# A change to a kernel

A Trainium2 kernel in Tile. Each change is traced through the code before it is run; then its result is given, and at the end why.

## The inputs

From the reference program:

~~~python
D_MODEL = 1024
BATCH = 1
SEQ = 1024
DEPTH = 2
GRID_W = 64
CTX_LEN = 256
N_MOD = 6
EPS = 1e-6
ROPE_THETA = 10000.0
BLOCK = 128
CONV_DIM = 512
MLA_HEADS = 8
MLA_Q_LORA = 256
MLA_KV_LORA = 128
MLA_NOPE = 64
MLA_ROPE = 32
MLA_V = 64
SWA_HEADS = 16
SWA_KV_HEADS = 4
SWA_HEAD_DIM = 64
WINDOW = 128
N_EXPERTS = 16
EC_CAPACITY = 2
D_FF_EXPERT = 1024
AB_SPLITS = [CONV_DIM, 2 * CONV_DIM, 3 * CONV_DIM, 3 * CONV_DIM + MLA_Q_LORA, 3 * CONV_DIM + MLA_Q_LORA + MLA_KV_LORA]
AB_IN = 3 * CONV_DIM + MLA_Q_LORA + MLA_KV_LORA + MLA_ROPE
AB_OUT = CONV_DIM + MLA_HEADS * MLA_V
SWA_QKV = (SWA_HEADS + 2 * SWA_KV_HEADS) * SWA_HEAD_DIM
N_EVEN = (DEPTH + 1) // 2
N_ODD = DEPTH // 2
kernel_name = "hybrid_dit_conv_mla_swa_ecmoe"
_drawn_inputs = setup_inputs
def setup_inputs(seed: int = 0) -> dict:
    key = jax.random.key(seed)
    ks = jax.random.split(key, 32)
    nrm = jax.random.normal
    D, F, E = D_MODEL, D_FF_EXPERT, N_EXPERTS
    f32 = jnp.float32
    return {
        "x": nrm(ks[0], (BATCH, SEQ, D), f32),
        "c": nrm(ks[1], (BATCH, D), f32),
        "ctx": nrm(ks[2], (BATCH, CTX_LEN, D), f32),
        "c_ctx": nrm(ks[3], (D,), f32),
        "mod_w": nrm(ks[4], (DEPTH, D, N_MOD * D), f32) * (0.5 * D ** -0.5),
        "mod_b": nrm(ks[5], (DEPTH, N_MOD * D), f32) * 0.01,
        "norm1_g": 1.0 + 0.01 * nrm(ks[6], (DEPTH, D), f32),
        "norm2_g": 1.0 + 0.01 * nrm(ks[7], (DEPTH, D), f32),
        "ab_w_in": nrm(ks[8], (N_EVEN, D, AB_IN), f32) * D ** -0.5,
        "conv_w": nrm(ks[9], (N_EVEN, 3, CONV_DIM), f32) * 3 ** -0.5,
        "conv_b": nrm(ks[10], (N_EVEN, CONV_DIM), f32) * 0.01,
        "mla_q_norm_g": 1.0 + 0.01 * nrm(ks[11], (N_EVEN, MLA_Q_LORA), f32),
        "mla_w_uq": nrm(ks[12], (N_EVEN, MLA_Q_LORA, MLA_HEADS * (MLA_NOPE + MLA_ROPE)), f32) * MLA_Q_LORA ** -0.5,
        "mla_kv_norm_g": 1.0 + 0.01 * nrm(ks[13], (N_EVEN, MLA_KV_LORA), f32),
        "mla_w_ukv": nrm(ks[14], (N_EVEN, MLA_KV_LORA, MLA_HEADS * (MLA_NOPE + MLA_V)), f32) * MLA_KV_LORA ** -0.5,
        "ab_w_out": nrm(ks[15], (N_EVEN, AB_OUT, D), f32) * AB_OUT ** -0.5,
        "swa_w_qkv": nrm(ks[16], (N_ODD, D, SWA_QKV), f32) * D ** -0.5,
        "swa_sink": nrm(ks[17], (N_ODD, SWA_HEADS), f32) * 0.5,
        "swa_w_out": nrm(ks[18], (N_ODD, SWA_HEADS * SWA_HEAD_DIM, D), f32) * (SWA_HEADS * SWA_HEAD_DIM) ** -0.5,
        "router_w": nrm(ks[19], (DEPTH, D, E), f32) * D ** -0.5,
        "exp_w_gate": nrm(ks[20], (DEPTH, E, D, F), f32) * D ** -0.5,
        "exp_w_up": nrm(ks[21], (DEPTH, E, D, F), f32) * D ** -0.5,
        "exp_w_down": nrm(ks[22], (DEPTH, E, F, D), f32) * F ** -0.5,
        "final_g": 1.0 + 0.01 * nrm(ks[23], (D,), f32),
    }
def setup_inputs(seed=0):
    import zlib
    import numpy as np
    out = dict(_drawn_inputs(seed))
    spreads = {}
    factors = {'ctx': 8.452,
     'mod_b': 4.027,
     'norm1_g': 22.716,
     'norm2_g': 64.0,
     'conv_b': 200.0,
     'mla_q_norm_g': 200.0,
     'mla_w_uq': 10.469,
     'mla_kv_norm_g': 200.0,
     'swa_sink': 8.0,
     'final_g': 200.0,
     'c_ctx': 3.152,
     'mla_w_ukv': 3.641,
     'swa_w_qkv': 2.741,
     'swa_w_out': 2.749}
    for name, (base, spread) in spreads.items():
        noise = np.random.default_rng([zlib.crc32(name.encode()), seed]).standard_normal(out[name].shape)
        drawn = base * np.exp(spread * noise) if base else spread * noise
        out[name] = __import__('jax').numpy.asarray(drawn.astype(out[name].dtype))
    for name, factor in factors.items():
        out[name] = (out[name] * factor).astype(out[name].dtype)
    return out
~~~

## The kernel

This version passes the check below. Parts that the changes do not touch are left out, as marked.

~~~python
import numpy as np
from functools import partial
from contextlib import ExitStack, contextmanager
import concourse.bass as bass
from concourse import mybir
from concourse._compat import with_exitstack
from concourse.masks import make_identity
F32 = mybir.dt.float32
QUEUES = {mybir.EngineType.PE, mybir.EngineType.Activation, mybir.EngineType.DVE, mybir.EngineType.Pool, mybir.EngineType.SP}
F32R = mybir.dt.float32r
BF16 = mybir.dt.bfloat16
I32 = mybir.dt.int32
# ... lines 13 to 15 left out
AX = mybir.AxisListType
PSUM = bass.MemoryType.PSUM
DRAM = bass.MemoryType.DRAM
D = 1024
NX = 1024
NC = 256
NT = NX + NC
TC = NC // 128
TX = NX // 128
# ... lines 25 to 32 stand in the diff
SWA_ORDER = [
    ("vh2", 2), ("lo0", 1), ("Q", 0), ("AV1", 2), ("mx2", 1), ("S3", 1), ("Qh", 0), ("vl2", 2),
    ("mu", 3), ("V0", 1), ("e2", 1), ("mx3", 1), ("T1", 1), ("vh0", 1), ("S0", 0), ("AV2", 2),
    ("vl0", 1), ("hi1", 1), ("ee", 2), ("T2", 1), ("e3", 1), ("hi2", 1), ("mx0", 0), ("AV3", 2),
    ("e0", 0), ("lo1", 1), ("AV4", 2), ("lo2", 1), ("S1", 0), ("se", 1), ("T3", 1), ("T0", 0),
    ("ob", 2), ("sum", 2), ("N", 2), ("hi3", 1), ("hi0", 0), ("ot", 2), ("mx1", 0), ("lo3", 1),
# ... lines 39 to 80 left out
def hybrid_block_kernel(ctx, tc, A, out, dbg=None, upto=99):
    nc = tc.nc
    dbg = dbg or {}
    pe, act, dve, pool, sp = nc.tensor, nc.scalar, nc.vector, nc.gpsimd, nc.sync
    def sbuf(name, side=None):
        return tc.tile_pool(name=name, bufs=1, side=side, reuse_waits="tile")
    const = ctx.enter_context(sbuf("const"))
# ... lines 88 to 98 left out
    def bank(tag, name):
        bufs, banks = cur["tags"][tag]
        return cur["p"].tile([128, 512 * banks], F32, tag=tag, bufs=bufs, name=name)
    ident = const.tile([128, 128], F32, name="ident")
    make_identity(nc, ident)
    ones = const.tile([128, 1], F32, name="ones")
    dve.memset(ones, 1.0)
    identr = const.tile([128, 128], F32R, name="identr")
# ... lines 107 to 112 stand in the diff
        act.activation(warm, src, f, scale=0.0)
    rp = ctx.enter_context(sbuf("route"))
    router = {}
# ... lines 116 to 127 left out
    def hilo(hi, lo, src):
        act.copy(hi, src)
# ... lines 130 to 134 left out
    def rstd_steps(pool_, ss, n, dim, tag, out=None):
        v = pool_.tile([128, max(n, 4)], F32, tag=tag + "v", bufs=2, name="v")[:, :n]
        t = pool_.tile([128, max(n, 4)], F32, tag=tag + "t", bufs=2, name="t")[:, :n]
        y = pool_.tile([128, max(n, 4)], F32, tag=tag + "y", bufs=6, name="y")[:, :n]
        dve.tensor_scalar(v, ss, dim * EPS, None, op0=ALU.add)
        yield
        dve.tensor_scalar(y.bitcast(I32), v.bitcast(I32), -0.5, 1597463007.0, op0=ALU.mult, op1=ALU.add)
        yield
        c = 1.0
        for _ in range(3):
# ... lines 145 to 183 left out
    class Ring:
        def __init__(self, raws):
            self.raws, self.turn = list(raws), 0
# ... lines 187 to 191 left out
        def tile(self, shape, dtype=F32):
            p, bufs = self.raws[self.turn]
            self.turn = (self.turn + 1) % len(self.raws)
            return p.tile(shape, dtype, tag="raw", bufs=bufs, name="raw")
    class Ahead:
        def __init__(self):
            self.st = ExitStack()
            self.pool = self.st.enter_context(sbuf("pre0"))
            self.close = self.st.close
            self.yT = self.pool.tile([128, 8, 128], F32, name="yT0")
# ... lines 202 to 204 left out
        def load(self):
            self.raw = [self.read(ring.tile([128, 2, D]), c) for c in range(3)]
            self.first = [ring.tile([128, 2, D], F32R) for _ in range(2)]
            pool.tensor_copy(self.first[0], self.raw[0])
            pool.tensor_sub(self.first[1], self.raw[0], self.first[0].bitcast(F32))
# ... lines 210 to 217 left out
    class Part:
        def __init__(self, cs, l, part, pool_):
            self.cs, self.l, self.part, self.pool = cs, l, part, pool_
            self.w = {}
        def load(self, k):
            self.w[k] = ring.tile([128, 2048])
            sp.dma_start(self.w[k], A["mod_w"][self.l, k * 128:(k + 1) * 128, self.part * 2048:(self.part + 1) * 2048])
# ... lines 225 to 229 left out
        def use(self, k):
# ... lines 231 to 236 left out
        def sum(self):
            dve.tensor_add(self.mb, self.pm, self.mb)
        def store(self):
            for s in range(2):
# ... lines 241 to 248 stand in the diff
            if k == 4:
                self.mb = self.pool.tile([128, 512], F32, tag="modbr", bufs=1, name="modb")
# ... lines 251 to 263 stand in the diff
                        dve.scalar_tensor_tensor(a, w[:, i], cv, a, op0=ALU.mult, op1=ALU.add)
                    else:
                        dve.tensor_scalar(a, w[:, i], cv, None, op0=ALU.mult)
        def sum(self):
            n = 64 * len(self.ss)
            pm, mb = bank(self.tag, "pm"), self.mb
            for j in range(2 * len(self.ss)):
                pe.matmul(pm[32 * j:32 * j + 32, :], ones.to_broadcast([128, 32]),
                          self.acc[j // 2][:, j % 2 * 512:j % 2 * 512 + 512], start=True, stop=True)
            dve.tensor_add(mb[:n], pm[:n, :], mb[:n])
            for s in self.ss:
# ... lines 275 to 281 stand in the diff
        n = 0
        for load in loads[:ahead]:
            load()
        for load, use in todo:
            yield
            use()
            if load:
                n += 1
                for more in loads[n + ahead - 1:n + ahead]:
                    more()
# ... lines 292 to 298 stand in the diff
            p = bank("B", "ptr")
            for j in range(min(4, n - b)):
                pe.transpose(p[:, j * 128:(j + 1) * 128], src[:, (b + j) * 128:(b + j + 1) * 128], ident)
            outs.append(p)
        return outs
    def layer0_conv(hp, wp, cp):
        hT = [[hp.tile([128, 8, 256], F32R, name=f"hT{g}_{i}") for i in range(2)] for g in range(5)]
# ... lines 306 to 310 left out
        dve.tensor_copy(cs, csil.rearrange("p (k s) -> p k s", s=2).unsqueeze(3).to_broadcast([128, 8, 2, 16]))
        cols = hp.tile([128, 2, 2, 8], F32, name="cols0")
        ngc = hp.tile([128, 8], F32, name="ngc")
        class Group:
            def __init__(self, g):
                self.g, self.s, self.p, self.diag, self.r = g, 1 if g == 0 else 0, {}, True, None
            def load(self):
                self.x = ring.tile([128, 2, D])
                sp.dma_start(self.x, A["xin"][self.g * 256:(self.g + 1) * 256, :].rearrange("(t p) n -> p t n", p=128))
            def sq(self, i):
                if not i:
                    self.ss = cp.tile([128, 2], F32, tag="ssx", bufs=2, name="ssx")
                junk = cp.tile([128, D], F32, tag="junk", bufs=1, name="junk")
                act.activation(junk, self.x[:, i], AF.Square, accum_out=self.ss[:, i:i + 1])
            def norm(self):
                r = yield from rstd_steps(cp, self.ss, 2, D, "rx")
# ... lines 327 to 364 left out
        class Chunk:
            def __init__(self, c0, n):
                self.c0, self.n, self.raw, self.wh, self.wl = c0, n, [], [], []
            def load(self, i):
                raw = ring.tile([128, 4, self.n])
                sp.dma_start(raw, A["w_in"][i * 512:(i + 1) * 512, self.c0:self.c0 + self.n].rearrange("(k p) c -> p k c", p=128))
                self.raw += [raw[:, :2], raw[:, 2:]]
# ... lines 372 to 430 left out
        while between:
# ... lines 432 to 437 left out
        rest = modulations([Row(0, r, ss, cp, ring.tile, "C") for r, ss in ROWS], 2)
        calls = [0]
        for j in range(4):
            w = chunks[j]
            if j == 1:
                table(AF.Exp)
# ... lines 444 to 448 left out
            def proj(f, g):
                p = bank("A", "pc")[:, :256]
                for k in range(8):
                    mm3(p, w.wh[k][:, f * 128:(f + 1) * 128], w.wl[k][:, f * 128:(f + 1) * 128],
# ... lines 453 to 459 stand in the diff
                yy = y[:, yo:yo + n]
                dve.tensor_scalar(yy, z[:, zo - 1:zo - 1 + n], cw[:, j, 0:1], None, op0=ALU.mult)
                dve.scalar_tensor_tensor(yy, z[:, zo:zo + n], cw[:, j, 1:2], yy, op0=ALU.mult, op1=ALU.add)
                dve.scalar_tensor_tensor(yy, z[:, zo + 1:zo + 1 + n], cw[:, j, 2:3], yy, op0=ALU.mult, op1=ALU.add)
            def gate(g, p):
                sl = slice(g * 256, (g + 1) * 256)
                dve.scalar_tensor_tensor(y[:, sl], y[:, sl], cw[:, j, 3:4], p, op0=ALU.add, op1=ALU.mult)
            for g in range(5):
# ... lines 468 to 485 left out
                act.copy(gcs[:, sl], proj(1, g))
# ... lines 487 to 513 left out
    def latents(lp, hT, w, rest, kvT, kT, latT):
# ... lines 515 to 520 left out
        class Latent:
            def __init__(self, g):
                self.g = g
                self.ss = lp.tile([128, 4], F32, tag="ssl", bufs=2, name="ssl")
                self.p, self.q, self.lat = {}, {}, {}
# ... lines 526 to 592 left out
    def layer0_mixer():
# ... lines 594 to 596 left out
        with sbuf("l0h") as hp, sbuf("l0w") as wp:
            with sbuf("l0c") as cp, sbuf("rawx", side="right") as rx:
                ring.more([(rx, 3)] * 3)
                hT, chunk, rest = layer0_conv(hp, wp, cp)
# ... lines 601 to 611 left out
        with sbuf("l0a") as ap_, sbuf("l0t") as tp:
# ... lines 613 to 616 left out
            class Head:
                ops = {}
                def K(self, h, j, tag):
# ... lines 620 to 624 left out
                    if j in (0, 2, 4):
                        c0 = j * 256
# ... lines 627 to 727 left out
            with sbuf("l0b") as bp, psum("l0s", S=(2, 2), M=(1, 1), T=(2, 1), O=(1, 1)):
                class Pair:
                    def __init__(self, h, g):
                        self.h, self.g = h, g
                        self.mxm = bp.tile([128, 2], F32, tag="mx", bufs=4, name="mx")
                        self.sm = [bp.tile([128, 3], F32, tag="sm", bufs=8, name="sm") for _ in range(2)]
                        self.P, self.Sb, self.last, self.PT = {}, {}, {}, None
# ... lines 735 to 746 left out
                    def S(self, u, c):
                        if c == "a":
                            self.Sb[u] = bank("S", "psc")
                        c0 = 0 if c == "a" else 512
# ... lines 751 to 759 left out
                    def eM(self, u):
                        act.activation(self.probabilities(u)[:, NT - 256:], self.Mb[:, u * 256:u * 256 + 256], AF.Exp,
                                       bias=self.sm[u][:, 2:3], accum_out=self.sm[u][:, 0:1])
                    def e(self, u):
                        act.activation(self.probabilities(u)[:, :1024], self.Sb[u], AF.Exp,
                                       bias=self.sm[u][:, 2:3], accum_out=self.sm[u][:, 1:2])
                    def sum(self, u):
# ... lines 767 to 808 left out
                class Few(Pair):
                    def __init__(self, h):
                        self.h, self.g = h, 0
                        self.mxm, self.sms = [bp.tile([128, 2], F32, tag=t, bufs=2, name=t) for t in ("fmx", "fsm")]
                        self.P = bp.tile([128, 2, NC], F32, tag="fP", bufs=1, name="fP")
                        self.PT = [bp.tile([128, TC, 256], F32R, tag=f"fpt{i}", bufs=1, name=f"fpt{i}") for i in range(2)]
# ... lines 815 to 823 left out
                    def sum(self):
# ... lines 825 to 843 left out
                for step in range(steps_):
# ... lines 845 to 849 left out
                    for name, late in MLA_ORDER:
# ... lines 851 to 853 left out
                        stem, _, i = name.partition("@")
# ... lines 855 to 868 left out
    class Weights:
        def __init__(self, l, ring, split):
            self.ring, self.split = ring, split
            self.more, self.less, self.tile = ring.more, ring.less, ring.tile
            self.raw, self.ready = [], []
            self.todo = []
            for e in range(E):
                for n in range(2):
                    for c in range(2):
                        for w in ("exp_w_gate", "exp_w_up"):
                            self.todo.append(A[w][l, e, c * 512:(c + 1) * 512, n * 512:(n + 1) * 512])
                for c in range(4):
                    cs = slice(c * 256, (c + 1) * 256)
                    w = A["exp_w_down"][l, e]
                    self.todo.append(w[cs, :] if e < E - 1 else w[:, cs])
        def load(self, n=1):
            for src in self.todo[:n]:
                raw = self.tile([128, src.shape[0] // 128, src.shape[1]])
                sp.dma_start(raw, src.rearrange("(k p) f -> p k f", p=128))
                self.raw.append(raw)
            del self.todo[:n]
# ... lines 890 to 897 left out
        def convert(self, n, eng=None):
            for _ in range(n):
                self.ready.append(self.parts(self.raw.pop(0), eng))
        def get(self, eng=None):
            if not self.ready:
                if not self.raw:
                    self.load()
                self.convert(1, eng)
            return self.ready.pop(0)
    class OutWeights:
        def __init__(self, name, w_dram, bufs):
            self.st = ExitStack()
            self.pool = self.st.enter_context(sbuf(name))
            self.y_st = ExitStack()
            self.yp = self.y_st.enter_context(sbuf("owy"))
            self.y = None
            self.w_dram, self.bufs, self.raw = w_dram, bufs, []
            self.close = self.st.close
        def load(self, n):
            for c in range(len(self.raw), n):
                raw = self.pool.tile([128, 2, D], F32, tag="raw", bufs=self.bufs, name="raw")
                sp.dma_start(raw, self.w_dram[c * 256:(c + 1) * 256, :].rearrange("(k p) f -> p k f", p=128))
                self.raw.append(raw)
        def parts(self, c, W):
            self.load(c + 1)
# ... lines 923 to 928 left out
    class Out:
        def __init__(self, l, w_out, res_x, res_c, h2x_, acc_x_, W, wp, yp):
            self.yp = yp
            self.l, self.w_out, self.W, self.wp = l, w_out, W, wp
            self.src = lambda t: res_c(t) if t < TC else res_x(t - TC)
            self.acc = lambda t: (acc_c.rearrange("(t j) n -> t (j n)", j=4)[t * 128:(t + 1) * 128, :] if t < TC
                                  else acc_x_[(t - TC) * 128:(t - TC + 1) * 128, :])
# ... lines 936 to 941 stand in the diff
            self.wl.append(l_)
        def gate(self, s):
            g1 = self.wp.tile([128, D], F32, tag="g1", bufs=2 - self.l, name="g1")
            sp.dma_start(g1, mod_row(self.l, s, 2).partition_broadcast(128))
            self.mods[s] = [g1]
        def scale_load(self, s):
            self.ng = self.wp.tile([128, D], F32, tag="h2", bufs=2, name="ng2")
            load_bcast(self.ng, A["norm2_g"], self.l * D, D)
            for i, n in ((4, "A2"), (3, "B2")):
                r = self.wp.tile([128, D], F32, tag=n, name=n)
                sp.dma_start(r, mod_row(self.l, s, i).partition_broadcast(128))
                self.mods[s].append(r)
        def scale(self, s):
            A2 = self.mods[s][1]
            dve.scalar_tensor_tensor(A2, A2, 1.0, self.ng, op0=ALU.add, op1=ALU.mult)
    class OutTile:
        def __init__(self, o, t):
            self.o, self.wp, self.t, self.s, self.pp, self.pt = o, o.wp, t, 1 if t < TC else 0, {}, {}
            self.i = t if t < TC else t - TC
# ... lines 961 to 970 left out
        def hi(self):
            act.copy(self.yh, self.yT)
# ... lines 973 to 985 left out
        def xn(self, n):
            if n == 0:
                self.x = self.wp.tile([128, D], F32, tag="xn", bufs=2, name="xn")
                self.ss = self.wp.tile([128, 2], F32, tag="ss", bufs=2, name="ss")
            ns = slice(n * 512, (n + 1) * 512)
            dve.tensor_tensor(self.x[:, ns], self.pp[n], self.o.mods[self.s][0][:, ns], op=ALU.mult)
# ... lines 992 to 994 left out
        def sq(self, n):
            act.activation(self.pp[n], self.x[:, n * 512:(n + 1) * 512], AF.Square, accum_out=self.ss[:, n:n + 1])
        def norm(self):
            ss = self.wp.tile([128, 1], F32, tag="nss", bufs=2, name="nss")
            dve.tensor_add(ss, self.ss[:, 0:1], self.ss[:, 1:2])
            rstd(self.wp, ss, 1, D, "n", self.o.rr[self.s][:, self.i:self.i + 1])
        def mul(self):
            self.h = self.wp.tile([128, D], F32, tag="h2", bufs=2, name="h2")
            dve.scalar_tensor_tensor(self.h, self.x, self.o.rr[self.s][:, self.i:self.i + 1], self.o.mods[self.s][1],
                                     op0=ALU.mult, op1=ALU.mult)
        def add(self):
            dve.tensor_add(self.h, self.h, self.o.mods[self.s][2])
        def mul_add(self):
            self.h = self.wp.tile([128, D], F32, tag="h2", bufs=2, name="h2")
            act.activation(self.h, self.x, AF.Copy, scale=self.o.rr[self.s][:, self.i:self.i + 1])
            for i, op in ((1, ALU.mult), (2, ALU.add)):
                pool.tensor_tensor(self.h, self.h, self.o.mods[self.s][i], op=op)
        def store(self):
            sp.dma_start(self.o.h2(self.t), self.h)
        def T(self, b):
            self.pt[b] = bank("B", "pxT")
            for j in range(4):
                pe.transpose(self.pt[b][:, j * 128:(j + 1) * 128], self.x[:, (b * 4 + j) * 128:(b * 4 + j + 1) * 128], ident)
        def copy(self, b):
            if b == 0:
# ... lines 1020 to 1031 stand in the diff
            o = Out(l, w_out, res_x, res_c, h2x_, acc_x_, W, wp, [w_out.yp, ys.enter_context(sbuf("owy2"))] if l else [wp])
            tiles = [OutTile(o, t) for t in list(range(TC, TT)) + ([0, 1] if l == 0 else [])]
            o.first = tiles[0]
            def run(g):
                for _ in g:
                    pass
            def take(g, n):
                for _ in range(n):
                    next(g, None)
            if l:
                tiles[0].yh, tiles[0].yl = w_out.y
                tiles[0].load_x()
                o.gate(0)
                tiles[1].load_y()
            else:
                tiles[0].load_y(w_out.yT)
                w_out.last(W)
                tiles[1].load_y()
                tiles[0].load_x()
                o.gate(0)
            o.scale_load(0)
            tk = wp.tile([128, 418], F32, name="tk")
            sp.dma_start(tk, A["route"])
            o.weights(0)
            if l == 0:
                tiles[0].hi()
# ... lines 1058 to 1068 stand in the diff
                    tiles[j + 2].load_y()
                if y:
# ... lines 1071 to 1073 left out
                if z:
                    z.load_x()
                    if z.s not in o.mods:
                        o.gate(z.s)
                m0, m1 = x.M(0, range(8)), x.M(1, range(8))
                if j == 0:
                    z.hi()
                    z.lo()
                    for ks in ([0], [1], [2, 3], [4, 5], [6, 7]):
                        yield from x.M(0, ks)
                        yield from x.M(1, ks)
                    x.xn(0)
                    x.sq(0)
# ... lines 1087 to 1097 stand in the diff
                y.copy(1)
                for _ in range(5):
                    next(m0)
# ... lines 1101 to 1104 left out
                    z.hi()
                if not y.s:
# ... lines 1107 to 1112 stand in the diff
                for _ in range(9):
                    next(m1)
                    yield
                x.T(0)
# ... lines 1117 to 1124 stand in the diff
                    if x.s:
                        o.scale_load(1)
                yield from m1
            def last(y):
# ... lines 1129 to 1131 left out
                y.T(1)
                if not y.s:
# ... lines 1134 to 1139 stand in the diff
                    y.store()
            for j in range(8):
                run(steps(j))
                W.load(W.first.get(j, 0))
                if j == 6:
# ... lines 1145 to 1152 stand in the diff
            else:
                ys.close()
                w_out.y_st.close()
                W.further(3)
                rest = last(tiles[7])
# ... lines 1158 to 1175 stand in the diff
                o.scale(1)
                for y in tiles[8:]:
# ... lines 1178 to 1189 stand in the diff
                pool.dma_start(dbg["xm0"][:NC], acc_c.rearrange("(t j) n -> t (j n)", j=4))
            pool.dma_start(dbg[f"xm{l}"][NC:], acc_x_)
    def load_routers(tag, l, ss, scratch):
        rw = scratch[:, 0].rearrange("p (k e) -> p k e", e=E)
        sp.dma_start(rw, A["router_w"][l].rearrange("(k p) e -> p k e", p=128))
        cs = [(s, scratch[:, 1 + 2 * i, :24].rearrange("p (r k) -> p r k", k=8), scratch[:, 2 + 2 * i]) for i, s in enumerate(ss)]
# ... lines 1196 to 1200 left out
        for s, c, sh in cs:
            dve.scalar_tensor_tensor(c[:, 0], c[:, 0], 1.0, c[:, 1], op0=ALU.add, op1=ALU.mult)
            ra = rp.tile([128, 8, E], F32, tag="rA", bufs=2, name="rA")
            dve.tensor_tensor(ra, rw, c[:, 0].unsqueeze(2).to_broadcast([128, 8, E]), op=ALU.mult)
            dve.tensor_tensor(sh.rearrange("p (k e) -> p k e", e=E), rw, c[:, 2].unsqueeze(2).to_broadcast([128, 8, E]), op=ALU.mult)
            router[l, s] = [ra]
        yield
        for s, c, sh in cs:
            pb = bank(tag, "prb")
            pe.matmul(pb[:, :128], ones.to_broadcast([128, 128]), sh, start=True, stop=True)
# ... lines 1211 to 1237 stand in the diff
        p = bank("B", "paf")
        for j in range(TC):
            pe.transpose(p[:E, j * 128:(j + 1) * 128], aff[:, j, :], ident)
        act.copy(work[0], p[:E, :NC])
# ... lines 1242 to 1252 left out
        p = bank("B", "pidx")
        gi = rp.tile([128, E], I32, tag="cgi", name="cgi")
        gv = rp.tile([128, E], F32, tag="cgv", name="cgv")
        gg = rp.tile([128, 4], I32, tag="cgg", name="cgg")
        for j in range(4):
            js = slice(32 * j, 32 * j + 32)
            pe.matmul(p[js, :E], idf, ident[:E, :E], start=True, stop=True)
            pe.matmul(p[js, E:2 * E], val, ident[:E, :E], start=True, stop=True)
        for j in range(4):
            js = slice(32 * j, 32 * j + 32)
            dve.tensor_scalar(gi[js, :], p[js, :E], 4.0, float(j), op0=ALU.mult, op1=ALU.add)
# ... lines 1264 to 1271 stand in the diff
        pe.transpose(p[:, :128], aff.rearrange("p t e -> p (t e)"), ident)
        work = [wp.tile([128, 128], F32, tag="rwork", bufs=2, name="work") for _ in range(2)]
        act.copy(work[0], p[:, :128])
        val = wp.tile([128, 128], F32, name="rval")
        ids = wp.tile([128, 128], U32, name="rids")
        for r in range(16):
# ... lines 1278 to 1281 left out
            if r < 15:
                dve.match_replace(w2, val[:, rs8], w, -1.0)
# ... lines 1284 to 1290 stand in the diff
        (act if l else sp).dma_start(lists[l].rearrange("(p i) c -> p i c", p=128), pair)
        def backwards(a):
            return bass.AP(tensor=a.tensor, offset=a.offset + 127, ap=[list(a.ap[0]), [-1, 128]])
        m, n = val, 128
        while n > 16:
            n //= 2
            b = wp.tile([max(n, 32), 128], F32, tag="rb", bufs=2, name="rb")
# ... lines 1298 to 1319 left out
        dve.tensor_reduce(tau, c, axis=AX.X, op=ALU.min)
# ... lines 1321 to 1328 left out
        dve.reduce_sum(tc_, tm, axis=AX.X)
        yield
        cm = wp.tile([128, 128], F32, tag="rb", bufs=2, name="rcm")
# ... lines 1332 to 1346 left out
        ind = wp.tile([128, 112], F32, tag="rb", bufs=2, name="rind")
# ... lines 1348 to 1361 left out
        routed[0] = look_up
# ... lines 1363 to 1371 left out
    class Last:
        def __init__(self, idf, pick, y):
            self.idf, self.pick, (self.yh, self.yl) = idf, pick, y
# ... lines 1375 to 1397 left out
    def moe(l, h2x_, acc_x_, routed, W, gates2, extra, last, early=None, then=None, finish=None, lent=None):
        gi, gv, xgs = {}, {}, {}
        XG, XH, HH, YO = CFG[l]
        with sbuf("moe") as mp, psum("mop", A=(4, 1), B=(2, 1), C=(2, 1)):
# ... lines 1402 to 1432 left out
            mods = modulations([Row(1, r, ss, lent, W.tile, "B") for r, ss in ROWS_NEXT], 1) if l == 0 else iter(())
            with tc.manual_schedule(engines=QUEUES):
# ... lines 1435 to 1440 left out
                xT = prep(0)
                if l == 0:
                    W.convert(1)
                    cgi, cgv, cgg = route_ctx(mp, routed[1])
            for e in range(E):
                look_up(e + 5)
                gather(e + 2)
                xh, xl = xT
# ... lines 1449 to 1452 left out
                for n in range(2):
                    pg, pu = bank("A", "pg"), bank("A", "pu")
                    pcg = bank("C", "pcg")[:, :256] if l == 0 else None
                    for c in range(2):
                        gr, gh, gl = W.get()
                        ur, uh, ul = W.get()
                        for j in range(4):
# ... lines 1460 to 1463 left out
                            pe.matmul(pu, xh[:, k], uh[:, j], start=False, stop=False)
                            pe.matmul(pg, xl[:, k], gh[:, j], start=False, stop=k == 7)
# ... lines 1466 to 1472 stand in the diff
                        if e == n == 0 and late:
                            cT = prep_ctx(0)
                        while late:
# ... lines 1476 to 1488 left out
                    if l == 0:
                        csl = mp.tile([64, 256], F32, tag="csl", bufs=1, name="csl")
                        cuc = mp.tile([64, 256], F32, tag="cuc", bufs=1, name="cuc")
                        act.copy(cuc, pcg[64:128, :])
                        act.activation(csl, pcg[:64, :], AF.Silu)
                        dve.tensor_tensor(csl, csl, cuc, op=ALU.mult)
                        p = bank("B", "pct")
                        for j in range(2):
                            pe.transpose(p[:, j * 64:(j + 1) * 64], csl[:, j * 128:(j + 1) * 128], ident[:64, :64])
                        act.copy(chT[:, n * 4:n * 4 + 4, :].rearrange("p (c j) t -> p j c t", j=2),
# ... lines 1499 to 1501 left out
                if e + 1 < E:
                    xT = prep(e + 1)
                    if l == 0 and (e + 1) % 4 == 0:
                        cT = prep_ctx(e + 1)
# ... lines 1506 to 1512 stand in the diff
                    last.choose(gi[e], mp.tile([128, NX], F32, tag="xg", bufs=XG, name="tokens"))
                    break
                pd = [bank("C", "pd") for _ in range(2)]
# ... lines 1516 to 1534 left out
                pool.indirect_dma_start(out=acc_x_, out_offset=bass.IndirectOffsetOnAxis(ap=gi[e], axis=0),
                                        in_=yo, in_offset=None, compute_op=ALU.add)
# ... lines 1537 to 1568 left out
    def layer1_mixer(st1, last, load_qkv, w_qkv, cols, x_first):
        with sbuf("l1w") as wp, psum("l1p", A=(4, 1), B=(2, 1), C=(2, 1)):
# ... lines 1571 to 1580 left out
            class Tile:
                def __init__(self, t):
                    self.t, self.s, self.pp = t, 1 if t < TC else 0, {}
                    self.rows = slice((t - TC) * 128, (t - TC + 1) * 128)
                def load(self):
                    t = self.t
                    if t in x_first:
                        self.xt = x_first[t]
                    else:
                        self.xt = wp.tile([128, D], F32, tag="xt", bufs=3, name="xt")
                    if self.s:
                        pool.dma_start(self.xt, acc_c.rearrange("(t j) n -> t (j n)", j=4)[t * 128:(t + 1) * 128, :])
                    else:
                        if t not in x_first:
                            pool.dma_start(self.xt, acc_x[self.rows, :])
# ... lines 1596 to 1602 left out
                def add(self):
# ... lines 1604 to 1610 left out
                def sq(self):
                    self.xr = wp.tile([128, D], F32, tag="xr", bufs=2, name="xr")
                    self.ss = wp.tile([128, 1], F32, tag="ss", bufs=3, name="ss")
# ... lines 1614 to 1621 left out
                def parts(self):
                    for b in range(2):
                        bs = slice(b * 4, b * 4 + 4)
                        h = wp.tile([128, 4, 128], F32, tag="h", bufs=2, name="h")
                        for k in range(4):
                            act.activation(h[:, k], self.pt[b][:, k * 128:(k + 1) * 128], AF.Identity,
                                           scale=cols[:, 2 + self.s, b * 4 + k:b * 4 + k + 1],
                                           bias=cols[:, self.s, b * 4 + k:b * 4 + k + 1])
# ... lines 1630 to 1669 left out
            tiles = [Tile(t) for t in (2, 3, 4, 5, 6, 7, 8, 0, 9, 1)]
# ... lines 1671 to 1777 left out
                def __init__(self, i, kv):
                    self.i, self.kv = i, kv
                    lo_b, hi_b = max(0, i - 1), min(TX - 1, i + 1)
                    self.nl = (hi_b - lo_b + 1) * 128
                    self.nk = NC + self.nl
                    self.l0 = NC + lo_b * 128
                    self.blocks = [0, 1] + [TC + b for b in range(lo_b, hi_b + 1)]
                    self.nb = len(self.blocks)
                    self.nm, self.sm, self.se_ = [ap_.tile([128, 4], F32, tag=t, bufs=4, name=t) for t in ("nm", "sm", "se")]
                    self.Sb, self.P, self.last, self.PT = {}, {}, {}, None
# ... lines 1788 to 1906 left out
    with ExitStack() as st:
        split = st.enter_context(sbuf("split0", side="right"))
        W = Weights(0, ring, split)
        W.first = {1: 1, 2: 1, 3: 1}
        gates2, routed = [], {}
        W.gates = lambda: gates2.extend(load_gates2(0, split))
# ... lines 1913 to 1919 left out
            def tile(self, shape, dtype, tag, **_):
                return lp.tile(shape, dtype, tag={"modacc0": "lyh", "modacc1": "lyl", "modbr": "pick"}[tag], bufs=1, name=tag)
# ... lines 1922 to 1934 left out
            steps(load_routers("B", 1, (0,), scratch), 9)
# ... lines 1936 to 1947 left out
        moe(0, h2x, acc_x, routed, W, gates2, EX[0], last, early, ahead, lent=Lent())
# ... lines 1949 to 1953 left out
    with ExitStack() as st:
        ring = st.enter_context(sbuf("ring1", side="right"))
        W = Weights(1, Ring([(ring, 4)] * 4 + [(pre.pool, 4)] * 4), ring)
        W.first = {j: 2 for j in range(1, 5)}
# ... lines 1958 to 1961 left out
        W.further = further
        gates2, routed = [], {}
        W.gates = lambda: gates2.extend(load_gates2(1, ring))
# ... lines 1965 to 1971 left out
                ss = fp.tile([128, TX, 2], F32, name="ss")
# ... lines 1973 to 1980 left out
                    dve.tensor_tensor(x, last.spread(t, 0, "A"), x, op=ALU.add)
                def quarter(c, j):
                    v = xs[j][:, :, c * 256:(c + 1) * 256]
                    dve.tensor_tensor(v, last.quarter(c, j, "A").rearrange("p (t n) -> p t n", t=2), v, op=ALU.add)
# ... lines 1985 to 2088 left out
    arrays, A = {}, {}
    for name, a in _layout({k: np.asarray(v) for k, v in inputs.items()}).items():
        arrays[f"in_{name}_dram"] = a
        A[name] = nc.dram_tensor(f"in_{name}_dram", a.shape, mybir.dt.from_np(a.dtype), kind="ExternalInput").ap()
# ... lines 2093 to 2097 left out
~~~

## The check

Each version is built for the chip and then run in the instruction-level simulator with its race detector on. The run must end, and the outputs must be finite and agree with the reference within bounds. A version can fail by a data race, a semaphore race, a deadlock, NaN or inf, wrong values, a read of memory that it has not written, or a refusal by the build. The simulator fills memory that was never written with NaN and refuses most reads of bytes that still belong to an earlier tile. Tile gives a tile its slot at its first write; tiles of one tag take their slots in the order in which the code first writes them, while other ready work may be reordered; a deadlock over slots is found when the kernel is built. The race detector takes semaphore waits and drains, with what follows from them, as order. Queue order serves between TensorE's matmuls and transposes, except in the row-tile case below; on another engine it does not order a compute instruction's write after an earlier compute instruction's read, whatever the distance. It also counts as data races, when nothing orders them, two engines on one PSUM bank and 32-partition quadrant, reads included; two matmuls from different row tiles of one tiling mode into one bank and quadrant; and two Pool instructions in which different Q7 cores both read or both write the same 16 partitions, the cores being counted from each operand's start partition. A wait on an engine's compute instruction covers its earlier compute instructions. Most reads of SBUF or PSUM bytes last written under another tensor's name are refused, padding included.

## Change 1, to the kernel above

~~~diff
--- before.py
+++ after.py
@@ -25,8 +25,7 @@
 TT = NT // 128
 CFG = [(2, 2, 4, 1), (2, 1, 2, 1)]
 EX = (2, 1)
-ROWS = [(3, (0, 1)), (4, (0, 1)), (2, (0, 1))]
-ROWS_OUT = [(5, (0, 1))]
+ROWS = [(3, (0, 1)), (4, (0, 1)), (2, (0, 1)), (5, (0, 1))]
 ROWS_NEXT = [(0, (0, 1)), (1, (0, 1)), (3, (0,)), (4, (0,)), (2, (0,)), (5, (0,))]
 E = 16
 EPS = 1e-6
@@ -107,6 +106,8 @@
     act.copy(identr, ident)
     identb = const.tile([128, 128], BF16, name="identb")
     act.copy(identb, ident)
+    fold = const.tile([128, E], F32, name="fold")
+    dve.reduce_sum(fold, ident.rearrange("p (q e) -> p e q", q=4)[:, :E], axis=AX.X)
     csil = const.tile([128, 16], F32, name="csil")
     warm = const.tile([128, 1], F32, name="warm")
     def table(f, src=ones):
@@ -241,8 +242,7 @@
                 pool.dma_start(modr[self.l, s, self.part * 2048:(self.part + 1) * 2048].rearrange("(j n) -> j n", j=4),
                                self.mb[16 * s::32, :])
     class Row:
-        def __init__(self, l, r, ss, pool_, tile, tag, n=2):
-            self.n = n
+        def __init__(self, l, r, ss, pool_, tile, tag):
             self.l, self.r, self.ss, self.pool, self.tile, self.tag = l, r, ss, pool_, tile, tag
             self.w = {}
         def load(self, k):
@@ -251,13 +251,13 @@
                 for j in range(2 * len(self.ss)):
                     sp.dma_start(self.mb[32 * j:32 * j + 32, :],
                                  _ap(A["mod_b"], (self.l * 6 + self.r) * D + j % 2 * 512, [[0, 32], [1, 512]]))
-            w = self.w[k] = self.tile([128, self.n, D])
-            sp.dma_start(w, A["mod_w"][self.l, k * 128:(k + self.n) * 128, self.r * D:(self.r + 1) * D].rearrange("(k p) n -> p k n", p=128))
+            w = self.w[k] = self.tile([128, 2, D])
+            sp.dma_start(w, A["mod_w"][self.l, k * 128:(k + 2) * 128, self.r * D:(self.r + 1) * D].rearrange("(k p) n -> p k n", p=128))
         def use(self, k):
             if not k:
                 self.acc = [self.pool.tile([128, D], F32, tag=f"modacc{s}", bufs=1, name="modacc") for s in self.ss]
             w = self.w.pop(k)
-            for i in range(self.n):
+            for i in range(2):
                 for s, a in zip(self.ss, self.acc):
                     cv = csil[:, 2 * (k + i) + s:2 * (k + i) + s + 1]
                     if k + i:
@@ -275,7 +275,7 @@
                 pool.dma_start(modr[self.l, s, self.r * D:(self.r + 1) * D].rearrange("(j n) -> j n", j=2),
                                mb[64 * s:64 * s + 64:32, :])
         def units(self):
-            return [(partial(self.load, k), partial(self.use, k)) for k in range(0, 8, self.n)] + [(None, self.sum)]
+            return [(partial(self.load, k), partial(self.use, k)) for k in range(0, 8, 2)] + [(None, self.sum)]
     def modulations(rows, ahead):
         todo = [u for x in rows for u in x.units()]
         loads = [load for load, _ in todo if load]
@@ -292,7 +292,6 @@
     def steps(gen, n):
         for _ in range(n):
             next(gen, None)
-    steps_of = steps
     def transposes8(src, n=8):
         outs = []
         for b in range(0, n, 4):
@@ -453,7 +452,7 @@
                         hT[g][0][:, k, :], hT[g][1][:, k, :], k == 0, k == 7)
                 if j or g > 1:
                     calls[0] += 1
-                    if calls[0] % 7 in (1, 4):
+                    if calls[0] % 5 in (1, 3):
                         next(rest, None)
                 return p
             def taps(zo, yo, n):
@@ -936,6 +935,12 @@
             self.h2 = lambda t: (h2c[t * 128:(t + 1) * 128, :] if t < TC else h2x_[(t - TC) * 128:(t - TC + 1) * 128, :])
             self.wh, self.wl, self.mods, self.lg = [], [], {}, {}
             self.rr = {s: rp.tile([128, TX], F32, tag="rr", bufs=2, name="rr") for s in range(2)}
+            self.aff = {s: p.tile([128, n, E], F32, tag=f"raff{s}", name="raff") for s, n, p in ((0, TX, wp), (1, TC, rp))[:2 - l]}
+            self.router = {}
+            for s in self.aff:
+                r = self.router[s] = wp.tile([128, 8, 32], F32, tag=("rpair", "rP1")[s], name="rP")
+                dve.memset(r[:, :, E:], 0.0)
+                dve.tensor_copy(r[:, :, :E], router[l, s][0])
         def weights(self, c):
             h_, l_ = self.w_out.parts(c, self.W)
             self.wh.append(h_)
@@ -1020,12 +1025,27 @@
                 self.xT = self.wp.tile([128, 8, 128], F32, tag="xT", bufs=1, name="xT")
             act.copy(self.xT[:, b * 4:b * 4 + 4, :], self.pt[b].rearrange("p (k t) -> p k t", t=128))
         def R(self):
+            p = bank("B", "plT")
+            for k in range(8):
+                q = k % 4 * 32
+                pe.matmul(p[q:q + 32, :128], self.o.router[self.s][:, k], self.xT[:, k], start=k < 4, stop=k >= 4)
+            self.lT = self.wp.tile([128, 128], F32, tag="rb", bufs=2, name="lT")
+            act.copy(self.lT, p[:, :128])
+        def F(self):
             lg = self.o.lg
             if self.s not in lg:
                 lg[self.s] = bank("C", "lg")
-            c0 = self.i * E
-            for k in range(8):
-                pe.matmul(lg[self.s][:, c0:c0 + E], self.xT[:, k], router[self.o.l, self.s][0][:, k], start=k == 0, stop=k == 7)
+            self.lg = lg[self.s][:, self.i * E:(self.i + 1) * E]
+            pe.matmul(self.lg, self.lT, fold, start=True, stop=True)
+        def soft(self):
+            a = self.o.aff[self.s][:, self.i, :]
+            m, d = [self.wp.tile([128, 1], F32, tag=t, bufs=2, name=t) for t in ("rm", "rd")]
+            dve.scalar_tensor_tensor(a, self.lg, self.o.rr[self.s][:, self.i:self.i + 1], router[self.o.l, self.s][1],
+                                     op0=ALU.mult, op1=ALU.add)
+            dve.tensor_reduce(m, a, axis=AX.X, op=ALU.max, negate=True)
+            act.activation(a, a, AF.Exp, bias=m, accum_out=d)
+            dve.reciprocal(d, d)
+            dve.tensor_scalar(a, a, d, None, op0=ALU.mult)
     def mixer_out(l, w_out, res_x, res_c, h2x_, acc_x_, routed, W):
         with sbuf("ow", side="right" if l else None) as wp, psum("owp", A=(4, 1), B=(2, 1), C=(2, 1)), tc.manual_schedule(engines=QUEUES):
             ys = ExitStack()
@@ -1058,11 +1078,6 @@
                 tiles[0].lo()
             for c in range(1, 4):
                 o.weights(c)
-            mods = iter(())
-            if l == 0:
-                def mod_tile(shape):
-                    return wp.tile(shape, F32, tag="modw", bufs=1, name="modw")
-                mods = modulations([Row(0, r, ss, wp, mod_tile, "B", 1) for r, ss in ROWS_OUT], 1)
             def steps(j):
                 x, y, z = tiles[j], tiles[j - 1] if j else None, tiles[j + 1] if j + 1 < len(tiles) else None
                 if j + 2 < len(tiles):
@@ -1087,11 +1102,9 @@
                     x.T(0)
                     x.copy(0)
                     return
-                next(mods, None)
                 for _ in range(9):
                     next(m0)
                     yield
-                next(mods, None)
                 y.T(1)
                 if not y.s:
                     y.norm()
@@ -1107,6 +1120,12 @@
                     if j == 1:
                         o.scale(0)
                     y.mul()
+                for _ in range(4):
+                    next(m0)
+                    yield
+                y.F()
+                if not y.s:
+                    y.soft()
                 yield from m0
                 x.xn(0)
                 x.sq(0)
@@ -1117,8 +1136,6 @@
                 x.copy(0)
                 if z:
                     z.lo()
-                elif l == 0:
-                    W.convert(1, pool)
                 if not y.s:
                     y.add()
                     y.store()
@@ -1134,6 +1151,9 @@
                     y.norm()
                 y.copy(1)
                 y.R()
+                y.F()
+                if not y.s:
+                    y.soft()
                 yield
                 if not y.s:
                     y.mul_add()
@@ -1145,8 +1165,10 @@
                     W.gates()
             if l == 0:
                 rest = steps(8)
-                take(rest, 15)
+                take(rest, 20)
                 def more():
+                    yield
+                    W.convert(1, pool)
                     yield from rest
                     yield from steps(9)
                     yield from last(tiles[9])
@@ -1158,18 +1180,19 @@
                 next(rest)
                 def more():
                     yield from rest
-                    for _ in range(4):
-                        for _ in range(12):
-                            yield
+                    for _ in range(2):
+                        yield
                         W.convert(1, pool)
                         W.load(1)
-            steps_of(mods, 9)
             fill = more()
-            for _ in route_x(wp, o.lg[0], o.rr[0], l, tk, routed):
+            for _ in route_x(wp, o.aff[0], l, tk, routed):
                 next(fill, None)
             run(fill)
+            if l:
+                W.convert(2)
+                W.load(2)
             if l == 0:
-                W.convert(1, pool)
+                W.convert(1)
                 W.load(2)
                 for y in tiles[8:]:
                     y.norm()
@@ -1178,12 +1201,9 @@
                     y.mul()
                     y.add()
                     y.store()
-                g = softmax_experts(wp, o.lg[1], o.rr[1], TC, 0, 1)
-                while 1 not in routed:
-                    try:
-                        next(g)
-                    except StopIteration as done:
-                        routed[1] = done.value
+                for y in tiles[8:]:
+                    y.soft()
+                routed[1] = o.aff[1]
                 table(AF.Silu)
         if f"xm{l}" in dbg:
             if l == 0:
@@ -1211,27 +1231,6 @@
             rb = rp.tile([128, E], F32, tag="rB", bufs=2, name="rB")
             dve.reduce_sum(rb, pb[:, :128].rearrange("p (k e) -> p e k", e=E), axis=AX.X)
             router[l, s].append(rb)
-    def softmax_experts(wp, lg, rr, nt, l, s):
-        W = [128, nt, E]
-        lv = lg[:, :nt * E].rearrange("p (t e) -> p t e", e=E)
-        m = wp.tile([128, nt], F32, tag=f"rm{s}", name="rm")
-        aff = (rp if s else wp).tile(W, F32, tag=f"raff{s}", name="raff")
-        dve.tensor_tensor(aff, lv, rr[:, :nt].unsqueeze(2).to_broadcast(W), op=ALU.mult)
-        yield
-        dve.tensor_tensor(aff, aff, router[l, s][1].unsqueeze(1).to_broadcast(W), op=ALU.add)
-        yield
-        dve.reduce_max(m, aff, axis=AX.X)
-        yield
-        dve.tensor_tensor(aff, aff, m.unsqueeze(2).to_broadcast(W), op=ALU.subtract)
-        act.activation(aff, aff, AF.Exp)
-        yield
-        dve.reduce_sum(m, aff, axis=AX.X)
-        yield
-        dve.reciprocal(m, m)
-        yield
-        dve.tensor_tensor(aff, aff, m.unsqueeze(2).to_broadcast(W), op=ALU.mult)
-        yield
-        return aff
     def route_ctx(wp, aff):
         cap = 2 * NC // E
         work = [wp.tile([E, NC], F32, tag="cwork", bufs=2, name="work") for i in range(2)]
@@ -1264,8 +1263,7 @@
             dve.tensor_copy(gg[js, :], p[js, j:E:4])
         dve.tensor_copy(gv, p[:, E:2 * E])
         return gi, gv, gg
-    def route_x(wp, lg, rr, l, tk, routed):
-        aff = yield from softmax_experts(wp, lg, rr, TX, l, 0)
+    def route_x(wp, aff, l, tk, routed):
         if l == 1:
             table(AF.Silu)
         p = bank("B", "paf")
@@ -1284,7 +1282,7 @@
                 yield
             dve.max_index(ids[:, rs8], val[:, rs8], w)
             yield
-        pair = wp.tile([128, 128, 2], F32, name="rpair")
+        pair = wp.tile([128, 128, 2], F32, tag="rpair", name="rpair")
         act.copy(pair[:, :, 0], val)
         dve.tensor_scalar(pair[:, :, 1].bitcast(I32), ids, tk[:, 417:418], None, op0=ALU.add)
         yield
@@ -1466,7 +1464,7 @@
                             pe.matmul(pu, xl[:, k], uh[:, j], start=False, stop=k == 7)
                         if l == 0:
                             late.append((c, gr, ur))
-                        if e and c:
+                        if e and n and c:
                             steps(mods, 1)
                         if e == n == c == 0:
                             continue
@@ -1506,7 +1504,7 @@
                 if l == 0 and e == E - 1:
                     table(AF.Exp, sil[:, 0:1])
                 if e:
-                    steps(mods, 1)
+                    steps(mods, 1 if e < E - 1 else 9)
                 wd = [W.get(pool if e == E - 1 and c % 2 else None) for c in range(4)]
                 if e == E - 1:
                     last = last()
~~~

### Trace

1. Diff in order.
 - `ROWS` gains row 5 and `ROWS_OUT` goes.
 - `fold` [128,16] is added to `const`.
 - `Row` loses `n` (always 2 now), and `steps_of` goes.
 - The `proj` pacing becomes `% 5 in (1, 3)`.
 - `Out.__init__` adds `aff` tiles (`raff0` in `wp`, `raff1` in `rp`) and padded routers [128,8,32] under tags `rpair` and `rP1`.
 - `R` writes a B bank and `lT` (tag `rb`). `F` writes the C bank `lg`. `soft` writes `aff`, `rm`, `rd`.
 - `mixer_out` drops its modulations, places `F`/`soft`, takes 20 instead of 15, and moves some weight conversions.
 - `softmax_experts` goes, `pair` takes tag `rpair`, and `moe` paces `mods` more thinly with 9 steps at the end.

2. `fold`. `ident` viewed as `"p (q e) -> p e q", q=4` is [128,32,4], and `[:, :E]` is [128,16,4]. Summing the last axis gives 1 where p % 32 == e, e < 16, and zero rows where p % 32 >= 16. `make_identity` writes `ident` earlier. The operand is fp32 SBUF with partitions from dim 0, so it is legal on DVE.

3. `R`. For k=0, q=0: out `p[0:32,:128]`, stationary [128,32], moving [128,128], start. k=3 gives q=96, start. k=4 returns to q=0 without start and with stop; k=7 ends q=96. Does a start at q=32 clear the sum at q=0? The Trainium skill's PSUM page gives the zero region as the bank times the quadrants written, so the four groups, each in its own quadrant, are independent. Contraction is 128 rows for all, so no two row tiles meet. Each quadrant gets k and k+4; all eight terms appear once.

4. Are the pad columns written? `dve.memset(r[:, :, E:], 0.0)` covers 16..31 and the copy covers 0..15. All 128 partitions of `p[:, :128]` are written before `act.copy(self.lT, ...)`, so no NaN reaches `F`. `F` computes lT.T @ fold: [128 tokens,16], the sum over q. That equals the old logits up to fp32 rounding order.

5. `lg` bank. Each `F` is one start+stop matmul at columns 16i. A later start clears bits, not data, so tile 8's logits survive tile 9's `F`. `soft` reads by DVE while the next `F` writes the same bank by PE; Tile serializes two engines on one bank of a tensor. C has 2 slots, and lg[0] and lg[1] fill them as before.

6. `soft`. The first operand is `lg` (the only PSUM tensor), the scalar is `rr[:, i]`, and the other tensor is the `rB` row [128,16]. That gives lg*rr + bias. `negate=True` max gives -max; Exp with that bias and `accum_out=d`, reciprocal and scale give softmax. For s=0, `y.norm()` is traced before `y.F()` in `steps` and in `last`. For s=1, `soft` comes after the `y.norm()` loop over `tiles[8:]`. The values agree with the removed function.

7. Is tile 7's row of `aff` written before `route_x` transposes it? At l=0, `steps(8)` has y = tiles[7]. Yields run 9, then presumably 5 and one more after `y.R()` (the lines after `next(m0)` are left out), then 4: 19. Call 20 runs `F` and `soft`, and `take(rest, 20)` reaches it. The old 15 was the same count plus one for 14. At l=1 `next(rest)` reaches the yield after `soft`. `m0` must supply 9+5+4; the body of `M` is left out, but eight k of three split products would give 24.

8. `rpair`. The padded router s=0 is 8*32*4 = 1024 B and `pair` is 128*2*4 = 1024 B, one slot. `pair` is first written in `route_x`, after `R` of tile 7, the last reader. Tiles 8 and 9 read `rP1`. No cycle.

9. B slots. In `steps`, pxT(1) is copied before `plT` is taken, and `plT` is copied to `lT` at once. Two slots suffice along the PE queue, because each wait is for a copy traced earlier.

10. `rb`, 2 slots, shared by `lT` and the merge tiles. Can `lT` split a ping-pong pair and close a cycle? With 24 yields per `M` and the one after `y.R()`, `steps` has 49. After 20, 29 remain; the opening yield adds 1. `R` of tile 8 lands near fill call 45 and `F` near 50, while the 16 rounds of `route_x` with about three yields each last to about 47, just before the first merge tile. If `b` is allocated between `R` and `F`, it has the other slot, and the next `b` at worst waits for `F`, which depends on earlier PE, Act and DVE work only.

11. The second case is `last(tiles[9])`, with `R` and `F` adjacent, near call 80. If only one `rb` tile is live, `lT` takes the other slot and frees it at `F`. If `rcm` and `rind` were both live with later PE readers, the Act copy would wait and `F` would block PE. The lines between them are left out, so this remains a possible hang but is not shown.

12. Conv pacing. Units: 4 rows x 5 = 20, needing 21 nexts. With three `proj` calls per group (assumed), calls are 9 + 45 = 54; residues 1 and 3 of 5 give 20 + 2 = 22. Before, 16 nexts for 15 units fitted exactly. `rest` also goes on to `latents`. Ring pressure: one j adds 6 nexts, about 5 loads, against about 4 before. The ring's other slots are left out. Row 5 is stored to `modr` before `W.gates()` at j == 6 reads it.

13. `moe`. 6 rows x 5 = 30 units, 31 nexts. Two per expert for e=1..14 is 28, e=15 adds 1 + 9 = 38. So `mods` is exhausted before `last = last()`, and the lent `lyh`, `lyl`, `pick` slots are done with. Rows 3 and 4 finish at next 21, e=11. Where `early` is called is left out.

14. Weights. l=0: two conversions before and after, three loads from `W.first`, then two. The first pool conversion only moves earlier, with its raw tile already loaded. l=1: 2 in the loop plus `W.convert(2)`, `W.load(2)`: four of each as before, every load after a conversion that frees a slot. Python names: `steps_of`, `ROWS_OUT` and `softmax_experts` have no printed user left.

15. Space. `ow` loses `modw` 4 KiB, the `modacc` pair 8 KiB and `modbr` 2 KiB, and gains about 1 KiB for `rP1` plus small columns. `const` grows 64 B.

16. Weighing. No certain fault appears. The riskiest new access is `lT` in the two-slot `rb` tag beside `route_x`; the adjacent `y.R()`, `y.F()` in `last` frees it at once, which closes it unless two merge tiles are live there. Next come the denser conv loads in the ring. The forecast is a pass, with a slot deadlock as the leading alternative.

Verdict before the run: it passes the check (chance of passing: 77 in 100).

### Result

The version passed the check. It also gave the right result on a Trainium2 chip.

## Why change 1 passed

A near version produced NaN or inf:

~~~text
NonfiniteError: modr_78 has 131072 nan elements, 100%
~~~

From that version to this one:

~~~diff
--- before.py
+++ after.py
@@ -1505,5 +1505,5 @@
                     table(AF.Exp, sil[:, 0:1])
                 if e:
-                    steps(mods, 1)
+                    steps(mods, 1 if e < E - 1 else 9)
                 wd = [W.get(pool if e == E - 1 and c % 2 else None) for c in range(4)]
                 if e == E - 1:
~~~

The easiest thing to break was the count of `mods` steps in layer 0's `moe`. `ROWS_NEXT` has six rows. Each gives four load/use units and one `sum`, 30 in all. `modulations` yields before each use, so finishing takes 31 `next` calls.

Under `if e and n and c:` an expert gives one call, and the call before `wd` gives another: two each for e = 1 to 15. With `steps(mods, 1)` everywhere that is 30. The first call only reaches the first yield, so 29 units run. The one left out is row 5's `sum`, which holds the `pool.dma_start(modr[...])` of layer 1's MoE gate. `steps(mods, 1 if e < E - 1 else 9)` makes it 28 + 1 + 9 = 38; the spare calls are harmless because `steps` uses `next(gen, None)`.

The message fits: 131072 = 128 × 1024, one 1024-wide `modr` row broadcast to 128 partitions, all NaN, as never-written memory is filled. The reader is likely `load_gates2(1, ring)`; its body is not printed and the message names no row.

The deciding rule is the generator count in the code, with the simulator's NaN fill. The near version on a chip: not run.

The trace in hindsight. The forecast was right. Step 13 decided it: 30 units, 31 nexts, 28 then 1 + 9 = 38, all of which recount correctly. It did not note that a plain 1 at e = 15 stops at 30, one short, and step 16 ranked `rb` above it.

Step 12 is false in "against about 4 before": 15 calls at 2 in 7 give 4.3 nexts, about 3.4 loads. Its 22 and 16 nexts are right.

Steps 7, 10, 11, 12 and 13 rested partly on left-out lines: the yields of `M`, the yields of `route_x`, live `rb` tiles, three `proj` calls per group, and where `early` runs. The pass settles that neither the `rb` slots nor the denser conv loads deadlock in this build.

To carry over. When a change thins the calls that pace a generator, recount the units plus the one call that only reaches the first yield, and check that the last unit, here the `sum` that stores the row, still runs before its reader.
